# A change to a kernel

A Trainium2 kernel in raw Bass. Each change is traced through the code before it is run; then its result is given, and at the end why.

## The inputs

From the reference program:

~~~python
D_MODEL = 1024
BATCH = 1
SEQ = 256
DEPTH = 1
MEM_LEN = 256
HEAD_DIM = 64
LRU_WIDTH = D_MODEL // 2
LRU_BLOCKS = 8
LRU_BLOCK_W = LRU_WIDTH // LRU_BLOCKS
CONV_W = 4
LRU_C = 8.0
MOBA_HEADS = 4
MOBA_WIDTH = MOBA_HEADS * HEAD_DIM
MOBA_BLOCK = 256
MOBA_TOPK = 3
Q_CHUNK = 128
MEM_HEADS = 4
MEM_WIDTH = MEM_HEADS * HEAD_DIM
MIX_WIDTH = LRU_WIDTH + MOBA_WIDTH + MEM_WIDTH
IN_WIDTH = 2 * LRU_WIDTH + 3 * MOBA_WIDTH + MEM_WIDTH
D_FF = ((8 * D_MODEL // 3 + 127) // 128) * 128
NORM_EPS = 1e-6
DEPTH_2 = 2
CHUNK = 64
Q_BLOCK = 128
EPS = 1e-6
MAX_OFFSET = 4096
HG_HEADS = 4
HG_DK = 128
HG_DV = 128
HG_WIDTH = HG_HEADS * HG_DV
MLA_HEADS = 8
MLA_NOPE = 64
MLA_ROPE = 32
MLA_V = 64
MLA_Q_LORA = 384
MLA_KV_LORA = 256
MLA_DQK = MLA_NOPE + MLA_ROPE
MLA_WIDTH = MLA_HEADS * MLA_V
ROPE_BASE = 10000.0
N_EXPERTS = 16
N_GROUPS = 4
EXPERTS_PER_GROUP = N_EXPERTS // N_GROUPS
TOPK_GROUPS = 1
TOP_K = 2
D_EXPERT = 512
IN_COLS = int(sum(IN_SIZES))
_drawn_inputs = setup_inputs
def setup_inputs(seed=0):
    out = dict(first_inputs(seed))
    for name, value in second_inputs(seed + 1).items():
        if name != "x":
            out[name + "_2"] = value
    return out
def setup_inputs(seed=0):
    import zlib
    import numpy as np
    out = dict(_drawn_inputs(seed))
    spreads = {}
    factors = {'ffn1_norm': 3.167,
     'mix_norm': 4.784,
     'mem_norm': 8.0,
     'lru_a_b': 27.211,
     'lru_x_b': 21.348,
     'moba_q_norm': 6.528,
     'moba_k_norm': 4.124,
     'mem_q_norm': 5.165,
     'mem_k_norm': 8.0,
     'ffn2_norm': 3.191,
     'norm1_g_2': 4.068,
     'hg_lb_logits_2': 4.631,
     'hg_norm_g_2': 29.069,
     'q_norm_g_2': 21.704,
     'kv_norm_g_2': 19.268,
     'final_g_2': 8.724,
     'lru_conv_b': 3.359,
     'norm2_g_2': 8.0,
     'router_bias_2': 8.0}
    for name, (base, spread) in spreads.items():
        noise = np.random.default_rng([zlib.crc32(name.encode()), seed]).standard_normal(out[name].shape)
        drawn = base * np.exp(spread * noise) if base else spread * noise
        out[name] = __import__('jax').numpy.asarray(drawn.astype(out[name].dtype))
    for name, factor in factors.items():
        out[name] = (out[name] * factor).astype(out[name].dtype)
    return out
~~~

## The kernel

This version passes the check below. Parts that the changes do not touch are left out, as marked.

~~~python
from contextlib import ExitStack
import numpy as np
import concourse.bass as bass
from concourse import mybir
F32 = mybir.dt.float32
F32R = mybir.dt.float32r
I32 = mybir.dt.int32
U8 = mybir.dt.uint8
ALU = mybir.AluOpType
ACT = mybir.ActivationFunctionType
AX = mybir.AxisListType
P = 128
SEQ = 256
T = SEQ // P
D = 1024
KC = D // P
EPS = 1e-6
HD = 64
LW = 512
LC = LW // P
LRU_C = 8.0
DFF = 2816
LAYERS = 2
HGH, DK = 4, 128
QL, KVL, ROPE, NOPE, MV = 384, 256, 32, 64, 64
MH = 8
DQK = NOPE + ROPE
# ... lines 28 to 55 left out
def build(nc, a):
    ctx = ExitStack()
    with ctx:
# ... lines 59 to 62 left out
        bank = [ctx.enter_context(nc.psum_tensor(f"bank{i}", [P, 512], F32)) for i in range(8)]
# ... lines 64 to 66 left out
        xn = sb("xn", [P, T, D])
# ... lines 68 to 73 left out
        ident = sb("ident", [P, P])
# ... lines 75 to 83 left out
        stat = sb("stat", [P, 8, 32])
        lbc = sb("lbc", [P, 8, HGH])
        lruc = sb("lruc", [P, 10, LC])
        level_mask = sb("level_mask", [P, 8, P])
        chunk_seg = sb("chunk_seg", [P, HGH * SEQ], U8)
        dist = sb("dist", [P, T, SEQ])
# ... lines 90 to 104 left out
        def view(at, *shape):
            n = int(np.prod(shape))
            assert at + n <= ARENA, (at, shape)
            v = arena[:, at:at + n]
            if len(shape) == 2:
                v = v.rearrange("p (a b) -> p a b", b=shape[1])
            if len(shape) == 3:
                v = v.rearrange("p (a b c) -> p a b c", b=shape[1], c=shape[2])
            if len(shape) == 4:
                v = v.rearrange("p (a b c d) -> p a b c d", b=shape[1], c=shape[2], d=shape[3])
            return v
# ... lines 116 to 123 left out
        hT_lo = rounded("hT_lo", 14336, KC, SEQ)
# ... lines 125 to 129 left out
        abrow = view(17664, LAYERS, P)
        mixT = view(0, KC, SEQ)
# ... lines 132 to 147 stand in the diff
        li = view(22544, LC, SEQ)
        lt = view(2048, LC, SEQ)
        lt2 = view(3072, LC, SEQ)
        gel = view(5120, LC, SEQ)
        lru_w_all = view(24576, 2, LC, P)
# ... lines 153 to 226 left out
        before = view(24096, P)
# ... lines 228 to 244 left out
        two = [b[:, :].rearrange("p (a c) -> p a c", a=2) for b in bank]
# ... lines 246 to 274 left out
        SMALL_IN = 16 * (1 + 3 + 4)
        def col(name, i=0, n=1):
            tile, at, _ = rows[name]
            return pcol[:, tile, at + i:at + i + n]
        stream, place, total = [], {}, 0
# ... lines 280 to 298 left out
        def dense(name, w_in, w_out):
            swiglu_tiles(name, DFF // FB,
                         lambda i, c: cols(w_in, i * (2 * FB) + c * FB, FB),
                         lambda i, c: cols(w_in, i * (2 * FB) + (DFF + c * FB), FB),
                         lambda i, c: rws(w_out, i * (2 * FB) + c * FB, FB // P))
# ... lines 304 to 310 stand in the diff
        dense("ffn2", a["ffn2_w_in"][0], a["ffn2_w_out"][0])
        for l in range(LAYERS):
            w2 = a["w_in_2"][l]
# ... lines 314 to 340 left out
        tiles_used = sem("tiles_used")
        ada_full = [sem(f"ada_full{n}") for n in range(2)]
        block = ctx.enter_context(nc.Block())
        def slot_view(pos, kind):
            w = ring[:, pos % RING, :]
            if kind == 3 * QL:
                return w[:, 0:3 * QL].rearrange("p (k n) -> p k n", k=3)
# ... lines 348 to 354 stand in the diff
            pe=(("gathered", KC), ("pos_turned", 2), ("pos_bc", NE // 2), ("w_psum", NE), ("m_hidT", NE), ("scattered", NE), ("put_round", len(QUARTER))),
# ... lines 356 to 366 left out
            return 6 * WIDE.index(e) + FIRST.index(kind)
# ... lines 368 to 374 stand in the diff
        split_tiles = w_in_tiles + layer_tiles[0] + layer_tiles[1]
        split_no = {name: j for j, name in enumerate(split_tiles)}
        own_hi = [f"w_out{n}.{l}" for l in range(LAYERS) for n in range(2)]
        hi_turn = {name: j % 2 for j, name in enumerate((z for z in split_tiles if z not in own_hi), 1)}
# ... lines 379 to 387 left out
        def _(sp):
            sp.dma_start(x[:, :, :], a["x"][0].rearrange("(t p) d -> p t d", p=P)).then_inc(s["x_in"], 16)
            sp.wait_ge(s["zeroed"], 1)
# ... lines 391 to 405 left out
            for entry in stream:
# ... lines 407 to 410 left out
                if len(entry) == 4:
                    _, gate, up, down = entry
# ... lines 413 to 450 left out
                _, n, gate, up, down = entry
# ... lines 452 to 491 left out
        def _(pool):
            done = [0]
            def link(ins):
                done[0] += 1
                ins.then_inc(s["pool_chain"], 1)
                pool.wait_ge(s["pool_chain"], done[0])
# ... lines 498 to 517 left out
            inv = np.float32(10000.0) ** (-np.arange(16, dtype=np.float32) / np.float32(16))
# ... lines 519 to 578 left out
        def _(act):
            A = act.activation
            def used(name):
                pos = place[name[0]] + name[1] if isinstance(name, tuple) else place[name]
                act.wait_ge(tiles_used, pos + 1)
# ... lines 584 to 613 left out
            def root(run):
                act.wait_ge(s["ms"], run)
                A(stat[:, 2, :], stat[:, 1, :], ACT.Sqrt).then_inc(s["root"], 1)
# ... lines 617 to 654 left out
            def split(name, after=None, halves=(0, 1)):
                pos, j = place[name], split_no[name]
                act.wait_ge(ring_full[pos % RING], 16 * (pos // RING + 1))
                used(after or split_tiles[j - 2])
                for half in halves:
                    c = slice(half * TILE // 2, (half + 1) * TILE // 2)
                    A(mix_hi(name)[:, c], ring[:, pos % RING, c], ACT.Copy).then_inc(s["mix_hi"], 1)
# ... lines 662 to 669 left out
                def split(i, q):
                    act.wait_ge(ring_full[(pos0 + q) % RING], 16 * i + 16 * ((pos0 + q) // RING + 1))
                    if q >= 2:
                        act.wait_ge(tiles_used, RING * i + (pos0 + q - 1))
                    for half in range(2):
                        c = slice(half * TILE // 2, (half + 1) * TILE // 2)
                        A(w_hi[:, q % 2, c], ring[:, (pos0 + q) % RING, c], ACT.Copy).then_inc(s["w_hi"], 1)
                def silu(i, c):
                    p = c % 2
                    act.wait_ge(tiles_used, RING * i + (pos0 + ffn_pos(n, "gate", c) + 1))
# ... lines 680 to 704 left out
            def sparse(l):
# ... lines 706 to 718 left out
                def expert_input(k):
                    act.wait_ge(s["gathered"], KC * l + k + 1)
                    A(xg[:, k, 0:2 * SEQ], IN_BANK[k][:, :], ACT.Identity, scale=modp[:, 1, k:k + 1],
                      bias=modp[:, 0, k:k + 1]).then_inc(s["xg_act"], 1)
# ... lines 723 to 805 left out
            def softmax_exp(event, run, src, dst, rows_, scale):
                act.wait_ge(s[event], run)
                for r in rows_:
                    ins = A(dst[:, r, :], src(r), ACT.Exp, bias=stat[:, 4, r:r + 1], scale=scale,
                            accum_out=stat[:, 5, r:r + 1])
# ... lines 811 to 813 left out
            act.wait_ge(s["zeroed"], 1)
# ... lines 815 to 821 left out
            roots = iter(range(1, 100))
            act.wait_ge(s["x_in"], 16)
            A(xn[:, 0, :], x[:, 0, :], ACT.Square, scale=D ** -0.5, accum_out=stat[:, 0, 0:1]).then_inc(s["sq"], 4)
# ... lines 825 to 833 left out
            act.wait_ge(s["zeroed"], 3)
            A(ccol[:, :], col("c", 0, KC), ACT.Silu).then_inc(s["csilu"], 1)
            n1 = DFF // FB
            ffn("ffn1", n1, 0, lambda: root(mem_root))
            for k in range(KC):
                if k % 2 == 0:
                    act.wait_ge(s["xnT"], 4 + k // 2 + 1)
                ins = A(memT[:, k, :], bank[4 + k // 2][:, (k % 2) * SEQ:(k % 2 + 1) * SEQ], ACT.Copy, scale=col("mem", k))
                if k % 2:
                    ins.then_inc(s["memT"], 1)
            norm()
# ... lines 845 to 908 stand in the diff
            norm()
            turn_parts(4, gain("ffn2"))
            ffn("ffn2", n1, n1)
            for l in range(LAYERS):
# ... lines 913 to 927 left out
                if l == 0:
                    act.wait_ge(s["ada_turned"], 3)
                    A(ada_rows, bank[3][:, :], ACT.Copy).then_inc(s["ada_rows"], 1)
# ... lines 931 to 955 left out
                def gate_out(n, src):
                    used(f"gates{n}.{l}")
                    A(G[:, :, n // 4, (n % 4) * FB:(n % 4 + 1) * FB],
                      src[:, :].rearrange("p (t c) -> p t c", t=T), ACT.Tanh, scale=0.5).then_inc(s["gates"], 1)
# ... lines 960 to 974 left out
                for n, L in enumerate(LEVELS):
# ... lines 976 to 1002 left out
                    elif n < 7:
                        act.wait_ge(s["mla_max"], 3 * l + n - 3)
                        for h in (range(MH), range(4), range(4, MH))[n - 4]:
                            p_, r = (p_first, h) if n == 4 else (p_second, MH + h)
                            ins = A(p_[:, h, :], p_[:, h, :], ACT.Exp, bias=stat[:, 4, r:r + 1],
                                    scale=DQK ** -0.5, accum_out=stat[:, 5, r:r + 1])
# ... lines 1009 to 1052 left out
        def _(pe):
            mm, tr = pe.matmul, pe.transpose
# ... lines 1055 to 1087 left out
            def by_feature(name, out, x_lo, turned=None):
                w = mix_parts(name)
                h_parts = (hT_hi, x_lo)
                order = [(j, k) for j in range(2) for k in range(KC)]
                if turned is not None:
                    order = [(j, k) for k in range(KC) for j in range(2)]
                for j, k in order:
                    if turned is not None and j == 0 and k % 2 == 0:
                        pe.wait_ge(s["hT_lo"], 4 * turned + k // 2 + 1)
                    for m, (wp, hp) in enumerate(PARTS):
                        ins = mm(out[:, j * SEQ:(j + 1) * SEQ], w[wp][:, k, j * P:(j + 1) * P], h_parts[hp][:, k, :],
                                 start=k == 0 and m == 0 and (turned is None or j == 0), stop=k == KC - 1 and m == 2,
                                 skip_group_check=turned is not None)
                ins.then_inc(tiles_used, 1)
            def by_token(name, out, x_lo):
                w = mix_parts(name)
                h_parts = (hT_hi, x_lo)
                for t in range(T):
                    for k in range(KC):
                        for m, (hp, wp) in enumerate(PARTS):
                            ins = mm(out[:, t * FB:(t + 1) * FB], h_parts[hp][:, k, t * P:(t + 1) * P], w[wp][:, k, :],
                                     start=k == 0 and m == 0, stop=k == KC - 1 and m == 2)
                ins.then_inc(tiles_used, 1)
# ... lines 1111 to 1145 left out
            def rows_product(pos, lhs, out, start, stop, i=0, by_quarter=False):
                landed(pos, i)
                w = slot_view(pos, 1024)
                for t, half in QUARTERS:
                    for kk in range(2):
                        ins = mm(out[2 * t + half][:, :], lhs[:, kk, t * P:(t + 1) * P],
                                 w[:, kk, half * 512:(half + 1) * 512],
                                 start=start and kk == 0, stop=stop and kk == 1)
                    if by_quarter and (t, half) != QUARTERS[-1]:
                        ins.then_inc(s["acc_quarter"], 1)
                ins.then_inc(tiles_used, 1)
# ... lines 1157 to 1443 left out
            pe.wait_ge(s["ident"], 1)
# ... lines 1445 to 1459 left out
            mem_product("mem_kv0", bank[1])
            pe.wait_ge(s["x"], 4)
            mem_product("mem_kv1", bank[2])
# ... lines 1463 to 1540 stand in the diff
            ffn("ffn2", n1, n1, 2)
            for l in range(LAYERS):
                run = l + 1
                turn()
                by_feature(f"proj0.{l}", bank[0], hT_lo_l, turned=3 + l)
                by_feature(f"proj1.{l}", bank[1], hT_lo_l)
                if l == 0:
                    ada_sums(1, bank[3])
                by_feature(f"proj6.{l}", bank[2], hT_lo_l)
# ... lines 1550 to 1592 left out
                def mla_scores(part):
                    for h in (range(MH), range(4), range(4, MH))[part]:
                        t, keys = (1, SEQ) if part else (0, P)
# ... lines 1596 to 1697 left out
                for n in range(4):
                    pe.wait_ge(s["mT_dve"], 4 * l + n + 1)
                    rows_parts(f"w_out{n}.{l}", [z[:, 2 * n:2 * n + 2, :] for z in mT_parts], acc, n == 0, n == 3,
                               by_quarter=n == 3)
# ... lines 1702 to 1712 left out
                pe.wait_ge(s["small_loads"], SMALL_IN)
# ... lines 1714 to 1756 left out
        def _(v):
            done = [0]
            def link(ins):
                done[0] += 1
                ins.then_inc(s["dve_chain"], 1)
                v.wait_ge(s["dve_chain"], done[0])
            ts, tt, stt, cp = v.tensor_scalar, v.tensor_tensor, v.scalar_tensor_tensor, v.tensor_copy
            M, AD = ALU.mult, ALU.add
# ... lines 1765 to 1781 stand in the diff
            as_rows = lambda z: z.rearrange("p t (h k q) -> p (t h) q k", h=2, k=4)
            def mean_square(t):
                squares[0] += 1
                roots[0] += 1
                v.wait_ge(s["sq"], 2 * squares[0])
                stt(stat[:, 2, t:t + 1], stat[:, 0, t:t + 1], EPS, stat[:, 1, t:t + 1], AD, AD).then_inc(s["ms"], 1)
            def scale_of(t):
                ms, root, inv, fix = [stat[:, n, t:t + 1] for n in (2, 3, 4, 6)]
                v.wait_ge(s["root"], roots[0])
                link(v.reciprocal(inv, root))
# ... lines 1792 to 1794 left out
                tt(inv, inv, fix, M).then_inc(s["inv"], 1)
                v.wait_ge(s["inv"], invs[0])
                c = slice(0, 512)
                ts(xn[:, t, c], x[:, t, c], inv, None, M).then_inc(s["xn"], 1)
# ... lines 1799 to 1839 left out
            def turn_parts(run, turned, scale, ks=range(KC)):
                for k in ks:
# ... lines 1842 to 1845 left out
                    if k % 2:
                        ins.then_inc(s["hT_lo"], 1)
            def turn_parts_biased(turned, scale, bias):
                for k in range(0, KC, 2):
# ... lines 1850 to 1856 left out
                    ins.then_inc(s["hT_lo"], 1)
            def split(name, halves=(0, 1)):
                pos, j = place[name], split_no[name]
                for half in halves:
                    v.wait_ge(s["mix_hi"], 2 * j + half + 1)
                    c = slice(half * TILE // 2, (half + 1) * TILE // 2)
                    ins = tt(w_lo[:, pos % RING, c], ring[:, pos % RING, c], mix_hi(name)[:, c].bitcast(F32), ALU.subtract)
                if halves[-1]:
                    ins.then_inc(s["mix_lo"], 1)
# ... lines 1866 to 1874 left out
                def split(i, q):
                    for half in range(2):
                        v.wait_ge(s["w_hi"], 2 * RING * i + (2 * (3 * base + q) + half + 1))
                        c = slice(half * TILE // 2, (half + 1) * TILE // 2)
                        slot = (pos0 + q) % RING
                        ins = tt(w_lo[:, slot, c], ring[:, slot, c], w_hi[:, q % 2, c].bitcast(F32), ALU.subtract)
                    ins.then_inc(s["w_lo"], 1)
# ... lines 1882 to 2027 left out
            def add_to_x(scale, whole_done, out=acc, behind_first=lambda half: None):
                for t, half in ((0, 0), (0, 1), (1, 0), (1, 1)):
# ... lines 2030 to 2035 left out
                    stt(xs, out[2 * t + half][:, :], scale, xs, M, AD).then_inc(s["x"], 1)
                    if t == 0:
                        behind_first(half)
            def add_gated_to_x(whole_done):
                for t, half in ((0, 0), (0, 1), (1, 0), (1, 1)):
# ... lines 2041 to 2047 left out
                    tt(x[:, t, c], x[:, t, c], xn[:, t, c], AD).then_inc(s["x"], 1)
            def modulation(l):
# ... lines 2050 to 2054 left out
                stt(modc[:, l, 32:40], modc[:, l, 32:40], 1.0, col("n2", 8 * l, 8), AD, M).then_inc(s["mod"], 1)
                v.wait_ge(s["mod"], l + 1)
            def gate_diag(l, c0):
                tt(diag[:, :, :], ident[:, :].unsqueeze(1).broadcast_to([P, KC, P]),
                   modc[:, l, c0:c0 + KC].unsqueeze(2).broadcast_to([P, KC, P]), M).then_inc(s["diag"], 1)
# ... lines 2060 to 2067 left out
            def rope_angles():
                v.wait_ge(s["patterns"], 2)
                v.wait_ge(s["small_loads"], SMALL_IN)
# ... lines 2071 to 2087 left out
                cp(stat[:, 6, 0:1], stat[:, 7, 0:1]).then_inc(s["small_in"], 1)
# ... lines 2089 to 2092 left out
            v.memset(prow[:, :, :], 0.0).then_inc(s["zeroed"], 1)
            v.memset(lru_w_all[:, :, :, :], 0.0).then_inc(s["zeroed"], 1)
            v.memset(row_pick[:, 0:12], 0.0)
            v.memset(row_pick[:, 12:13], 1.0)
            v.memset(row_pick[:, 13:], 0.0).then_inc(s["zeroed"], 1)
# ... lines 2098 to 2103 left out
            cp(pcol[:, :, :].rearrange("p a b -> p (a b)"), bank[0][:, 0:2 * P])
            cp(abcol[:, :, :].rearrange("p a b -> p (a b)"), bank[1][:, 0:LAYERS * 48]).then_inc(s["pcol"], 1)
            v.wait_ge(s["pcol"], 1)
            turn_parts(1, 0, gain("ffn1"))
            def memory_rows():
                v.wait_ge(s["mem_in"], 16)
                normalise(memx, memn).then_inc(s["xn"], 1)
            n1 = DFF // FB
            ffn("ffn1", n1, 0, (memory_rows,))
# ... lines 2113 to 2125 stand in the diff
            l0, l1 = col("lb", 0, 4), col("lb", 4, 4)
            link(tt(lbc[:, 4, :], l0, l1, ALU.max))
            tt(lbc[:, 0, :], l0, lbc[:, 4, :], ALU.subtract)
# ... lines 2129 to 2137 stand in the diff
            link(tt(lbc[:, 3, :], lbc[:, 3, :], lbc[:, 4, :], M))
            link(tt(lbc[:, 5, :], lbc[:, 2, :], lbc[:, 3, :], AD))
            tt(lbc[:, 0, :], lbc[:, 2, :], lbc[:, 2, :], ALU.subtract)
# ... lines 2141 to 2237 stand in the diff
            add_to_x(1.0, lambda: used("w_out1"), MIX_ACC)
# ... lines 2239 to 2242 left out
            add_to_x(0.5, lambda: v.wait_ge(tiles_used, place["ffn2"] + 3 * n1),
                     behind_first=lambda half: split(layer_tiles[0][0], (half,)))
            scale = DK ** -0.5
            v.wait_ge(s["patterns"], 2)
            for l in range(LAYERS):
# ... lines 2248 to 2362 left out
                for n, L in enumerate(LEVELS):
# ... lines 2364 to 2379 left out
                    if 4 <= n < 7:
                        v.wait_ge(s["mla_s"], 3 * l + n - 3)
                        if n == 4:
                            scores, r0 = p_first, 0
# ... lines 2384 to 2597 left out
~~~

## The check

Each version is built for the chip and then run in the instruction-level simulator with its race detector on. The run must end, and the outputs must be finite and agree with the reference within bounds. A version can fail by a data race, a semaphore race, a deadlock, NaN or inf, wrong values, a read of memory that it has not written, or a refusal by the build. The simulator fills memory that was never written with NaN and refuses most reads of bytes that still belong to an earlier tile. The race detector takes semaphore waits and drains, with what follows from them, as order. Queue order serves between TensorE's matmuls and transposes, except in the row-tile case below; on another engine it does not order a compute instruction's write after an earlier compute instruction's read, whatever the distance. It also counts as data races, when nothing orders them, two engines on one PSUM bank and 32-partition quadrant, reads included; two matmuls from different row tiles of one tiling mode into one bank and quadrant; and two Pool instructions in which different Q7 cores both read or both write the same 16 partitions, the cores being counted from each operand's start partition. A wait on an engine's compute instruction covers its earlier compute instructions. Most reads of SBUF or PSUM bytes last written under another tensor's name are refused, padding included.

## Change 1, to the kernel above

~~~diff
--- before.py
+++ after.py
@@ -132,16 +132,19 @@
         memx = view(19456, T, D)
         memn = view(21504, T, D)
         memT = view(19456, KC, SEQ)
-        qk4 = view(6144, 4, 512)
+        W_IN_ORDER = (0, 1, 7, 4, 5, 6, 2, 3)
         qkT = view(8192, 4, 2, SEQ)
         v2 = view(4096, 2, T, 256)
-        att_p = view(11264, 16, SEQ)
+        att_p = (view(12288, 8, SEQ), view(6144, 8, SEQ))
         moba_pT = view(15872, 1536)
         mem_pT = view(17408, 4, T, SEQ)
-        QK_BANK = (bank[1], bank[2], bank[3], bank[6])
-        S_BANK = ((bank[4], bank[5], bank[7], bank[1]), (bank[2], bank[3], bank[6], bank[4]))
-        PT_BANK = ((bank[5], bank[7], bank[1]), (bank[2], bank[3], bank[6], bank[4]))
-        MIX_ACC = (bank[1], bank[2], bank[3], bank[5])
+        QK_IN = (bank[6], bank[7], bank[5], bank[1])
+        QK_BANK = (bank[6], bank[7], bank[1], bank[5])
+        LRU_BANK = (bank[3], bank[4], bank[1], bank[5])
+        S_BANK = ((bank[3], bank[4], bank[6], bank[7]), (bank[1], bank[5], bank[3], bank[4]))
+        PT_BANK = ((bank[7], bank[2], bank[5]), (bank[1], bank[3], bank[4], bank[6]))
+        PV_BANK = (bank[3], bank[1])
+        MIX_ACC = (bank[4], bank[6], bank[2], bank[7])
         xl = view(19456, LC, SEQ + 4)
         xb = view(20496, LC, SEQ)
         lr = view(21520, LC, SEQ)
@@ -304,7 +307,7 @@
         dense("ffn1", a["ffn1_w_in"][0], a["ffn1_w_out"][0])
         for n in range(2):
             tile(f"mem_kv{n}", cols(a["mem_w_kv"][0], n * FB, FB))
-        for n in range(8):
+        for n in W_IN_ORDER:
             tile(f"w_in{n}", cols(a["w_in"][0], n * FB, FB))
         for n in (2, 3, 0, 1):
             tile(f"w_out{n}", rws(a["w_out"][0], n * FB, 2))
@@ -348,7 +351,7 @@
             if kind in (512, 1024):
                 return w.rearrange("p (k n) -> p k n", n=kind)
             return w[:, 0:KC * kind].rearrange("p (k n) -> p k n", k=KC)
-        MIX_STEP = dict(lru_xb=1, qkn=2, qk_dve=3, mem_pT_out=4, lru_m2=5, mix_lru=6)
+        MIX_STEP = dict(mem_qkn=1, lru_xb=2, mem_qk=3, moba_qkn=4, moba_qk=5, mem_pT_out=6, lru_m2=7, mix_lru=8)
         SLOT_COUNTS = dict(
             act=(("xg_act", KC // 2), ("moe_hi", 12 * len(WIDE)), ("pick_own", NE - 1),
                  ("wide_in", len(WIDE)), ("narrow_in", len(NARROW)), ("m_silu", NE), ("m_hid_hi", NE), ("ye_hi", NE), ("pos_out", NE // 2)),
@@ -368,7 +371,7 @@
         def ring_tile(buf, pos, kind):
             w = buf[:, pos % buf.shape[1], :]
             return w.rearrange("p (k n) -> p k n", n=kind)
-        w_in_tiles = [f"w_in{n}" for n in range(8)]
+        w_in_tiles = [f"w_in{n}" for n in W_IN_ORDER]
         TAIL = ("br_b0", "br_b1", "w_out0", "br_a0", "br_a1", "w_out1", "w_out2", "w_out3")
         layer_tiles = [[f"proj{n}.{l}" for n in (0, 1, 6, 7, 2, 3, 4, 5)] + [f"misc{n}.{l}" for n in range(3)]
                        + [f"gates{n}.{l}" for n in range(8)] + [f"{name}.{l}" for name in TAIL] for l in range(LAYERS)]
@@ -845,64 +848,81 @@
             split("w_in0", after=("ffn1", 3 * n1 - 2))
             split("w_in1", after=("ffn1", 3 * n1 - 1))
             turn_parts(3, gain("mix"))
+            rows_ = xn[:, :, :].rearrange("p t d -> p (t d)")
+            def square_piece(w, name):
+                used(name)
+                A(rows_[:, w * 512:(w + 1) * 512], QK_IN[w][:, :], ACT.Square).then_inc(s["qk_sq"], 1)
+            def qk_out(w, run):
+                act.wait_ge(s["qkT"], run)
+                A(qkT[:, w], QK_BANK[w][:, :].rearrange("p (a c) -> p a c", a=2), ACT.Identity, scale=col("heads", w))\
+                    .then_inc(s["qk_act"], 1)
+            square_piece(3, "mem_kv0")
             used("mem_kv1")
             A(v2[:, 1], two[2], ACT.Copy).then_inc(s["v_out"], 1)
-            act.wait_ge(s["zeroed"], 4)
-            for n in range(2):
-                split(f"w_in{2 + n}")
-                ins = A(xl[:, 2 * n:2 * n + 2, 3:3 + SEQ], two[3 + n], ACT.Copy)
-            ins.then_inc(s["xl"], 1)
             act.wait_ge(s["small_in"], 2)
             A(lruc[:, 2, :], lruc[:, 1, :], ACT.Exp, scale=-1.0)
             A(lbc[:, 2, :], lbc[:, 0, :], ACT.Exp)
             A(lbc[:, 3, :], lbc[:, 1, :], ACT.Exp).then_inc(s["small_exp"], 1)
-            split("w_in4")
+            act.wait_ge(s["zeroed"], 4)
+            for n, name in enumerate(("w_in7", "w_in4")):
+                split(name)
+                ins = A(xl[:, 2 * n:2 * n + 2, 3:3 + SEQ], two[3 + n], ACT.Copy)
+            ins.then_inc(s["xl"], 1)
             split("w_in5")
+            square_piece(2, "w_in7")
+            root(next(roots))
             split("w_in6")
-            split("w_in7")
-            for n in range(2):
-                ins = A(gel[:, 2 * n:2 * n + 2, :], two[5 + n], ACT.Gelu_apprx_tanh)
-            ins.then_inc(s["xl"], 1)
-            used("w_in6")
-            A(v2[:, 0], two[2], ACT.Copy).then_inc(s["v_out"], 1)
+            square_piece(0, "w_in4")
+            split("w_in2")
+            square_piece(1, "w_in5")
+            qk_out(2, 1)
             root(next(roots))
             act.wait_ge(s["lru_gates"], 1)
-            for c in range(LC):
-                A(lr[:, c, :], bank[2 + c // 2][:, (c % 2) * SEQ:(c % 2 + 1) * SEQ], ACT.Sigmoid, bias=col("ab", c))
-                ins = A(li[:, c, :], bank[4 + c // 2][:, (c % 2) * SEQ:(c % 2 + 1) * SEQ], ACT.Sigmoid, bias=col("xb", c))
+            for g, gate, bias in ((0, lr, "ab"), (1, li, "xb")):
+                for c in range(LC):
+                    ins = A(gate[:, c, :], LRU_BANK[2 * g + c // 2][:, (c % 2) * SEQ:(c % 2 + 1) * SEQ], ACT.Sigmoid, bias=col(bias, c))
             ins.then_inc(s["lru_ri"], 1)
-            act.wait_ge(s["qkT"], 1)
-            for w in range(2):
-                ins = A(qkT[:, w], QK_BANK[w][:, :].rearrange("p (a c) -> p a c", a=2), ACT.Identity, scale=col("heads", w))
-            ins.then_inc(s["qk_act"], 1)
             act.wait_ge(s["lru_ri"], 1)
             for c in range(LC):
                 A(lt[:, c, :], lr[:, c, :], ACT.Tanh, scale=lruc[:, 9, c:c + 1])
+            used("w_in6")
+            A(v2[:, 0], two[2], ACT.Copy).then_inc(s["v_out"], 1)
+            split("w_in3")
+            qk_out(0, 2)
+            act.wait_ge(s["att_max"], 1)
+            for r in range(8):
+                h, t = r // 2, r % 2
+                ins = A(att_p[1][:, r, :], S_BANK[1][2 * t + h % 2][:, (h // 2) * SEQ:(h // 2 + 1) * SEQ], ACT.Exp,
+                        bias=stat[:, 4, 8 + r:9 + r], scale=HD ** -0.5, accum_out=stat[:, 5, 8 + r:9 + r])
+            ins.then_inc(s["att_exp"], 1)
             for c in range(LC):
                 ins = A(lt2[:, c, :], lr[:, c, :], ACT.Exp, scale=lruc[:, 8, c:c + 1])
             ins.then_inc(s["lru_a"], 1)
-            act.wait_ge(s["att_max"], 1)
-            for r in range(8):
-                keys = SEQ if r % 2 else P
-                ins = A(att_p[:, r, 0:keys], att_p[:, r, 0:keys], ACT.Exp, bias=stat[:, 4, r:r + 1], scale=HD ** -0.5,
-                        accum_out=stat[:, 5, r:r + 1])
-            ins.then_inc(s["att_exp"], 1)
-            act.wait_ge(s["att_max"], 2)
-            for r in range(8, 16):
-                h, t = (r - 8) // 2, r % 2
-                ins = A(att_p[:, r, :], S_BANK[1][2 * t + h % 2][:, (h // 2) * SEQ:(h // 2 + 1) * SEQ], ACT.Exp,
-                        bias=stat[:, 4, r:r + 1], scale=HD ** -0.5, accum_out=stat[:, 5, r:r + 1])
-            ins.then_inc(s["att_exp"], 1)
+            for t in range(T):
+                act.wait_ge(s["att_max"], 2 + t)
+                keys = SEQ if t else P
+                for r in range(t, 8, T):
+                    ins = A(att_p[0][:, r, 0:keys], att_p[0][:, r, 0:keys], ACT.Exp, bias=stat[:, 4, r:r + 1], scale=HD ** -0.5,
+                            accum_out=stat[:, 5, r:r + 1])
+                ins.then_inc(s["att_exp"], 1)
+            used("w_in3")
+            for n, gate_bank in enumerate((two[2], two[5])):
+                ins = A(gel[:, 2 * n:2 * n + 2, :], gate_bank, ACT.Gelu_apprx_tanh)
+            ins.then_inc(s["xl"], 1)
             act.wait_ge(s["att_pT"], 1)
+            for h in range(2):
+                ins = A(mem_pT[:, h].rearrange("p a b -> p (a b)"), PT_BANK[1][h][:, :], ACT.Copy)
+            ins.then_inc(s["pT_out"], 1)
+            act.wait_ge(s["att_pT"], 2)
             for n in range(3):
                 ins = A(moba_pT[:, n * 512:(n + 1) * 512], PT_BANK[0][n][:, :], ACT.Copy)
-            ins.then_inc(s["moba_pT_out"], 1)
+            ins.then_inc(s["pT_out"], 1)
             act.wait_ge(s["att_pv"], 1)
-            A(mixT[:, 4:6, :], PT_BANK[0][0][:, :].rearrange("p (a c) -> p a c", a=2), ACT.Copy)
+            A(mixT[:, 6:8, :], PV_BANK[1][:, :].rearrange("p (a c) -> p a c", a=2), ACT.Copy).then_inc(s["mix_heads"], 1)
             act.wait_ge(s["att_pv"], 2)
-            A(mixT[:, 6:8, :], PT_BANK[1][0][:, :].rearrange("p (a c) -> p a c", a=2), ACT.Copy).then_inc(s["mix_heads"], 1)
+            A(mixT[:, 4:6, :], PV_BANK[0][:, :].rearrange("p (a c) -> p a c", a=2), ACT.Copy).then_inc(s["mix_heads"], 1)
             act.wait_ge(s["mix_step_dve"], MIX_STEP["lru_m2"])
-            A(lt[:, :, :], lt[:, :, :], ACT.Sqrt, scale=2.0).then_inc(s["lru_mult"], 1)
+            A(lt[:, :, :], lt[:, :, :], ACT.Sqrt).then_inc(s["lru_mult"], 1)
             act.wait_ge(s["ada_turned"], 1)
             A(ada_rows, bank[0][:, :], ACT.Copy).then_inc(s["ada_rows"], 1)
             ffn_begin("ffn2")
@@ -1463,78 +1483,89 @@
             turn()
             by_feature("w_in0", bank[3], hT_lo, turned=1)
             by_feature("w_in1", bank[4], hT_lo)
-            by_feature("w_in2", bank[5], hT_lo)
-            by_feature("w_in3", bank[6], hT_lo)
-            by_token("w_in4", bank[7], hT_lo)
-            pe.wait_ge(s["qk_in"], 1)
-            by_token("w_in5", bank[1], hT_lo)
-            pe.wait_ge(s["v_out"], 1)
-            by_token("w_in6", bank[2], hT_lo)
-            pe.wait_ge(s["xl"], 1)
-            by_token("w_in7", bank[3], hT_lo)
-            pe.wait_ge(s["small_loads"], SMALL_IN)
-            pe.wait_ge(s["mix_step_dve"], MIX_STEP["lru_xb"])
-            pe.wait_ge(s["xl"], 2)
-            pe.wait_ge(s["v_out"], 2)
-            pe.wait_ge(s["qk_in"], 2)
-            for g in range(2):
-                for c in range(LC):
-                    ins = mm(bank[2 + 2 * g + c // 2][:, (c % 2) * SEQ:(c % 2 + 1) * SEQ], lru_w_all[:, g, c, :],
-                             xb[:, c, :], start=True, stop=True)
-            ins.then_inc(s["lru_gates"], 1)
-            pe.wait_ge(s["mix_step_dve"], MIX_STEP["qkn"])
-            pe.wait_ge(s["lru_ri"], 1)
+            by_token("w_in7", bank[5], hT_lo)
+            by_token("w_in4", bank[6], hT_lo)
+            by_token("w_in5", bank[7], hT_lo)
             rows_ = xn[:, :, :].rearrange("p t d -> p (t d)")
-            for w in range(4):
-                for pair in range(2):
-                    for t in range(T):
-                        ins = tr(QK_BANK[w][:, pair * SEQ + t * P:pair * SEQ + (t + 1) * P],
-                                 rows_[:, w * 512 + t * 256 + pair * P:w * 512 + t * 256 + (pair + 1) * P], ident[:, :])
-            ins.then_inc(s["qkT"], 1)
-            pe.wait_ge(s["qk_act"], 1)
-            pe.wait_ge(s["mix_step_dve"], MIX_STEP["qk_dve"])
-            for att in range(2):
+            def turn_heads(ws):
+                for w in ws:
+                    for pair in range(2):
+                        for t in range(T):
+                            ins = tr(QK_BANK[w][:, pair * SEQ + t * P:pair * SEQ + (t + 1) * P],
+                                     rows_[:, w * 512 + t * 256 + pair * P:w * 512 + t * 256 + (pair + 1) * P], ident[:, :])
+                ins.then_inc(s["qkT"], 1)
+            def scores(att):
                 for t in range(T):
                     keys = P if att == 0 and t == 0 else SEQ
                     for par in range(2):
-                        if att and t and par:
-                            pe.wait_ge(s["att_bank"], 1)
                         for pair in range(2):
                             ins = mm(S_BANK[att][2 * t + par][:, pair * keys:(pair + 1) * keys],
                                      qkT[par * HD:(par + 1) * HD, 2 * att, pair, t * P:(t + 1) * P],
                                      qkT[par * HD:(par + 1) * HD, 2 * att + 1, pair, 0:keys], start=True, stop=True)
                     ins.then_inc(s["att_s"], 1)
+            pe.wait_ge(s["mix_step_dve"], MIX_STEP["mem_qkn"])
+            turn_heads((2, 3))
+            pe.wait_ge(s["xl"], 1)
+            pe.wait_ge(s["small_loads"], SMALL_IN)
+            pe.wait_ge(s["mix_step_dve"], MIX_STEP["lru_xb"])
+            for g in range(2):
+                if g:
+                    pe.wait_ge(s["qk_act"], 1)
+                    pe.wait_ge(s["mix_step_dve"], MIX_STEP["mem_qk"])
+                for c in range(LC):
+                    ins = mm(LRU_BANK[2 * g + c // 2][:, (c % 2) * SEQ:(c % 2 + 1) * SEQ], lru_w_all[:, g, c, :],
+                             xb[:, c, :], start=True, stop=True)
+            ins.then_inc(s["lru_gates"], 1)
+            pe.wait_ge(s["v_out"], 1)
+            by_token("w_in6", bank[2], hT_lo)
+            pe.wait_ge(s["lru_ri"], 1)
+            scores(1)
+            pe.wait_ge(s["mix_step_dve"], MIX_STEP["moba_qkn"])
+            turn_heads((0, 1))
+            pe.wait_ge(s["v_out"], 2)
+            by_feature("w_in2", bank[2], hT_lo)
+            pe.wait_ge(s["qk_act"], 2)
+            pe.wait_ge(s["mix_step_dve"], MIX_STEP["moba_qk"])
+            pe.wait_ge(s["att_exp"], 1)
+            scores(0)
+            by_feature("w_in3", bank[5], hT_lo)
             pe.wait_ge(s["att_p"], 1)
-            for c in range(12):
-                h, (t, kb) = c // 3, ((0, 0), (1, 0), (1, 1))[c % 3]
-                ins = tr(PT_BANK[0][c // 4][:, (c % 4) * P:(c % 4 + 1) * P], att_p[:, 2 * h + t, kb * P:(kb + 1) * P], ident[:, :])
-            ins.then_inc(s["att_pT"], 1)
-            pe.wait_ge(s["att_p"], 2)
+            pe.wait_ge(s["att_bank"], 2)
             for h in range(4):
                 for t in range(T):
                     for kb in range(T):
                         ins = tr(PT_BANK[1][h][:, kb * SEQ + t * P:kb * SEQ + (t + 1) * P],
-                                 att_p[:, 8 + 2 * h + t, kb * P:(kb + 1) * P], ident[:, :])
+                                 att_p[1][:, 2 * h + t, kb * P:(kb + 1) * P], ident[:, :])
             ins.then_inc(s["att_pT"], 1)
-            pe.wait_ge(s["moba_pT_out"], 1)
-            for h in range(4):
-                o = (h % 2) * HD
-                out = PT_BANK[0][0][o:o + HD, (h // 2) * SEQ:(h // 2 + 1) * SEQ]
-                mm(out, v2[:, 0, 0, h * HD:(h + 1) * HD], moba_pT[:, 3 * h * P:(3 * h + 2) * P], start=True, stop=False)
-                ins = mm(out[:, P:SEQ], v2[:, 0, 1, h * HD:(h + 1) * HD], moba_pT[:, (3 * h + 2) * P:(3 * h + 3) * P], start=False, stop=True)
-            ins.then_inc(s["att_pv"], 1)
+            pe.wait_ge(s["att_p"], 2)
+            pe.wait_ge(s["xl"], 2)
+            for c in range(12):
+                h, (t, kb) = c // 3, ((0, 0), (1, 0), (1, 1))[c % 3]
+                ins = tr(PT_BANK[0][c // 4][:, (c % 4) * P:(c % 4 + 1) * P], att_p[0][:, 2 * h + t, kb * P:(kb + 1) * P], ident[:, :])
+            ins.then_inc(s["att_pT"], 1)
+            pe.wait_ge(s["pT_out"], 1)
             pe.wait_ge(s["mix_step_dve"], MIX_STEP["mem_pT_out"])
             for h in range(4):
                 for kb in range(T):
                     o = (h % 2) * HD
-                    ins = mm(PT_BANK[1][0][o:o + HD, (h // 2) * SEQ:(h // 2 + 1) * SEQ],
+                    ins = mm(PV_BANK[1][o:o + HD, (h // 2) * SEQ:(h // 2 + 1) * SEQ],
                              v2[:, 1, kb, h * HD:(h + 1) * HD], mem_pT[:, h, kb, :], start=kb == 0, stop=kb == T - 1)
             ins.then_inc(s["att_pv"], 1)
-            pe.wait_ge(s["mix_heads"], 1)
-            for n in (2, 3, 0, 1):
+            pe.wait_ge(s["pT_out"], 2)
+            for h in range(4):
+                o = (h % 2) * HD
+                out = PV_BANK[0][o:o + HD, (h // 2) * SEQ:(h // 2 + 1) * SEQ]
+                mm(out, v2[:, 0, 0, h * HD:(h + 1) * HD], moba_pT[:, 3 * h * P:(3 * h + 2) * P], start=True, stop=False)
+                ins = mm(out[:, P:SEQ], v2[:, 0, 1, h * HD:(h + 1) * HD], moba_pT[:, (3 * h + 2) * P:(3 * h + 3) * P], start=False, stop=True)
+            ins.then_inc(s["att_pv"], 1)
+            for n in (3, 2, 0, 1):
+                if n == 3:
+                    pe.wait_ge(s["mix_heads"], 1)
+                if n == 2:
+                    pe.wait_ge(s["mix_heads"], 2)
                 if n == 0:
                     pe.wait_ge(s["mix_step_dve"], MIX_STEP["mix_lru"])
-                rows_product(place[f"w_out{n}"], mixT[:, 2 * n:2 * n + 2, :], MIX_ACC, n == 2, n == 1, by_quarter=n == 1)
+                rows_product(place[f"w_out{n}"], mixT[:, 2 * n:2 * n + 2, :], MIX_ACC, n == 3, n == 1, by_quarter=n == 1)
             ada_turn(0, bank[0])
             turn()
             pe.wait_ge(s["mod"], 1)
@@ -1765,17 +1796,18 @@
             def used(name):
                 v.wait_ge(tiles_used, place[name] + 1)
             roots = [0]
-            def inverse_root(n, width, meanwhile=None):
+            def inverse_root(n, width, meanwhile=None, first=0):
+                sums, mean, root, inv, fix = [stat[:, q, first:first + n] for q in (0, 1, 2, 3, 6)]
                 roots[0] += 1
-                ts(stat[:, 1, 0:n], stat[:, 0, 0:n], 1.0 / width, EPS, M, AD).then_inc(s["ms"], 1)
+                ts(mean, sums, 1.0 / width, EPS, M, AD).then_inc(s["ms"], 1)
                 if meanwhile:
                     meanwhile()
                 v.wait_ge(s["root"], roots[0])
-                link(v.reciprocal(stat[:, 3, 0:n], stat[:, 2, 0:n]))
-                link(tt(stat[:, 6, 0:n], stat[:, 3, 0:n], stat[:, 3, 0:n], M))
-                link(tt(stat[:, 6, 0:n], stat[:, 6, 0:n], stat[:, 1, 0:n], M))
-                link(ts(stat[:, 6, 0:n], stat[:, 6, 0:n], -0.5, 1.5, M, AD))
-                link(tt(stat[:, 3, 0:n], stat[:, 3, 0:n], stat[:, 6, 0:n], M))
+                link(v.reciprocal(inv, root))
+                link(tt(fix, inv, inv, M))
+                link(tt(fix, fix, mean, M))
+                link(ts(fix, fix, -0.5, 1.5, M, AD))
+                link(tt(inv, inv, fix, M))
             squares = [0]
             invs = [0]
             by_row = lambda z: z.rearrange("p t (h q k) -> p (t h) q k", h=2, k=4)
@@ -2113,13 +2145,9 @@
             add_to_x(0.5, lambda: v.wait_ge(tiles_used, place["ffn1"] + 3 * n1))
             both_scales()
             split("w_in0")
-            used("mem_kv0")
-            cp(qk4[:, 3, :], bank[1][:, :]).then_inc(s["qk_in"], 1)
             split("w_in1")
             turn_parts(3, 1, gain("mix"))
-            used("mem_kv1")
             v.memset(xl[:, :, 0:3], 0.0).then_inc(s["zeroed"], 1)
-            split("w_in2")
             link(tt(group_sum[:, :], ident[:, 0:NE], ident[:, 32:32 + NE], AD))
             link(tt(group_sum[:, :], group_sum[:, :], ident[:, 64:64 + NE], AD))
             tt(group_sum[:, :], group_sum[:, :], ident[:, 96:96 + NE], AD).then_inc(s["small_in"], 1)
@@ -2129,9 +2157,61 @@
             tt(lbc[:, 1, :], l1, lbc[:, 4, :], ALU.subtract)
             link(ts(lruc[:, 0, :], col("lam", 0, 4), -1.0, None, M))
             tt(lruc[:, 1, :], lruc[:, 0, :], col("lam", 0, 4), ALU.max).then_inc(s["small_in"], 1)
-            split("w_in3")
+            rows_ = xn[:, :, :].rearrange("p t d -> p (t d)")
+            by_head = lambda w: rows_[:, w * 512:(w + 1) * 512].rearrange("p (r c) -> p r c", c=HD)
+            def sum_squares(w, n):
+                v.wait_ge(s["qk_sq"], n)
+                return v.tensor_reduce(stat[:, 0, 8 * w:8 * w + 8], by_head(w), AX.X, AD)
+            def scale_heads(ws):
+                for w in ws:
+                    ins = tt(by_head(w), QK_IN[w][:, :].rearrange("p (r c) -> p r c", c=HD),
+                             stat[:, 3, 8 * w:8 * w + 8].unsqueeze(2).broadcast_to([P, 8, HD]), M)
+                ins.then_inc(s["mix_step_dve"], 1)
+            def qk_out(w, run):
+                v.wait_ge(s["qkT"], run)
+                ts(qkT[:, w].rearrange("p a b -> p (a b)"), QK_BANK[w][:, :], col("heads", w), None, M)\
+                    .then_inc(s["mix_step_dve"], 1)
+            def taps(j):
+                for c in range(LC):
+                    w = col("convw", 4 * j + c)
+                    if j == 0:
+                        ins = ts(xb[:, c, :], xl[:, c, 0:SEQ], w, col("convb", c), M, AD)
+                    else:
+                        ins = stt(xb[:, c, :], xl[:, c, j:j + SEQ], w, xb[:, c, :], M, AD)
+                if j < 3:
+                    link(ins)
+                else:
+                    ins.then_inc(s["mix_step_dve"], 1)
+            sum_squares(3, 1)
+            split("w_in7")
+            v.wait_ge(s["small_exp"], 1)
+            link(ts(lruc[:, 3, :], lruc[:, 2, :], 2.0, None, AD))
+            link(v.reciprocal(lruc[:, 3, :], lruc[:, 3, :]))
+            link(tt(lruc[:, 3, :], lruc[:, 2, :], lruc[:, 3, :], M))
+            link(tt(lruc[:, 4, :], lruc[:, 3, :], lruc[:, 3, :], M))
+            link(ts(lruc[:, 5, :], lruc[:, 4, :], 1.0 / 21, None, M))
+            for n in range(19, 2, -2):
+                link(stt(lruc[:, 5, :], lruc[:, 5, :], 1.0 / n, lruc[:, 4, :], AD, M))
+            link(stt(lruc[:, 6, :], lruc[:, 5, :], 1.0, lruc[:, 3, :], AD, M))
+            link(ts(lruc[:, 7, :], lruc[:, 0, :], 0.0, None, ALU.max))
+            link(stt(lruc[:, 5, :], lruc[:, 6, :], 2.0, lruc[:, 7, :], M, AD))
+            ts(lruc[:, 8, :], lruc[:, 5, :], -LRU_C, None, M)
+            link(ts(lruc[:, 9, :], lruc[:, 5, :], LRU_C, None, M))
             split("w_in4")
-            v.wait_ge(s["small_exp"], 1)
+            v.wait_ge(s["xl"], 1)
+            taps(0)
+            taps(1)
+            split("w_in5")
+            link(sum_squares(2, 2))
+            inverse_root(16, HD, lambda: taps(2), first=16)
+            scale_heads((2, 3))
+            taps(3)
+            split("w_in6")
+            sum_squares(0, 3)
+            qk_out(3, 1)
+            link(sum_squares(1, 4))
+            inverse_root(16, HD, lambda: split("w_in2"))
+            scale_heads((0, 1))
             link(tt(lbc[:, 4, :], lbc[:, 2, :], lbc[:, 3, :], AD))
             link(v.reciprocal(lbc[:, 4, :], lbc[:, 4, :]))
             tt(lbc[:, 2, :], lbc[:, 2, :], lbc[:, 4, :], M)
@@ -2141,97 +2221,58 @@
             link(tt(lbc[:, 1, :], lbc[:, 5, :], lbc[:, 2, :], ALU.subtract))
             for l in range(LAYERS):
                 link(ts(lbc[:, 6 + l, :], lbc[:, l, :], -1.0, 1.0, M, AD))
-            split("w_in5")
-            link(ts(lruc[:, 3, :], lruc[:, 2, :], 2.0, None, AD))
-            link(v.reciprocal(lruc[:, 3, :], lruc[:, 3, :]))
-            link(tt(lruc[:, 3, :], lruc[:, 2, :], lruc[:, 3, :], M))
-            link(tt(lruc[:, 4, :], lruc[:, 3, :], lruc[:, 3, :], M))
-            link(ts(lruc[:, 5, :], lruc[:, 4, :], 1.0 / 21, None, M))
-            split("w_in6")
-            for n in range(19, 2, -2):
-                link(stt(lruc[:, 5, :], lruc[:, 5, :], 1.0 / n, lruc[:, 4, :], AD, M))
-            link(stt(lruc[:, 6, :], lruc[:, 5, :], 1.0, lruc[:, 3, :], AD, M))
-            link(ts(lruc[:, 7, :], lruc[:, 0, :], 0.0, None, ALU.max))
-            link(stt(lruc[:, 5, :], lruc[:, 6, :], 2.0, lruc[:, 7, :], M, AD))
-            ts(lruc[:, 8, :], lruc[:, 5, :], -LRU_C, None, M)
-            link(ts(lruc[:, 9, :], lruc[:, 5, :], LRU_C, None, M))
-            split("w_in7")
-            v.wait_ge(s["xl"], 1)
-            for j in range(4):
-                for c in range(LC):
-                    w = col("convw", 4 * j + c)
-                    if j == 0:
-                        ins = ts(xb[:, c, :], xl[:, c, 0:SEQ], w, col("convb", c), M, AD)
-                    else:
-                        ins = stt(xb[:, c, :], xl[:, c, j:j + SEQ], w, xb[:, c, :], M, AD)
-                if j < 3:
-                    link(ins)
-            ins.then_inc(s["mix_step_dve"], 1)
-            used("w_in4")
-            cp(qk4[:, 0, :], bank[7][:, :])
-            used("w_in5")
-            cp(qk4[:, 1, :], bank[1][:, :])
-            used("w_in7")
-            cp(qk4[:, 2, :], bank[3][:, :]).then_inc(s["qk_in"], 1)
-            v.wait_ge(s["qk_in"], 2)
-            rows_ = xn[:, :, :].rearrange("p t d -> p (t d)")
-            qk_flat = qk4[:, :, :].rearrange("p w c -> p (w c)")
-            link(tt(rows_, qk_flat, qk_flat, M))
-            link(v.tensor_reduce(stat[:, 0, 0:32], rows_.rearrange("p (r c) -> p r c", c=HD), AX.X, AD))
-            inverse_root(32, HD)
-            tt(rows_.rearrange("p (r c) -> p r c", c=HD), qk_flat.rearrange("p (r c) -> p r c", c=HD),
-               stat[:, 3, 0:32].unsqueeze(2).broadcast_to([P, 32, HD]), M).then_inc(s["mix_step_dve"], 1)
-            v.wait_ge(s["qkT"], 1)
-            for w in range(2, 4):
-                ins = ts(qkT[:, w].rearrange("p a b -> p (a b)"), QK_BANK[w][:, :], col("heads", w), None, M)
-            ins.then_inc(s["mix_step_dve"], 1)
             for t in range(T):
                 v.wait_ge(s["att_s"], t + 1)
+                for par in range(2):
+                    for pair in range(2):
+                        r = 8 + 2 * (2 * pair + par) + t
+                        ins = v.tensor_reduce(stat[:, 7, r:r + 1], S_BANK[1][2 * t + par][:, pair * SEQ:(pair + 1) * SEQ], AX.X, ALU.max)
+            link(ins)
+            ts(stat[:, 4, 8:16], stat[:, 7, 8:16], -HD ** -0.5, None, M).then_inc(s["att_max"], 1)
+            qk_out(1, 2)
+            split("w_in3")
+            v.wait_ge(s["att_exp"], 1)
+            link(v.reciprocal(stat[:, 6, 8:16], stat[:, 5, 8:16]))
+            for r in range(8):
+                ins = ts(att_p[1][:, r, :], att_p[1][:, r, :], stat[:, 6, 8 + r:9 + r], None, M)
+            ins.then_inc(s["att_p"], 1)
+            by_t = att_p[0].rearrange("p (h t) c -> p h t c", t=T)
+            neg_top, sums, top, inv_sum = [stat[:, n, 0:8].rearrange("p (h t) -> p h t", t=T) for n in (4, 5, 7, 6)]
+            for t in range(T):
+                v.wait_ge(s["att_s"], 3 + t)
                 keys = SEQ if t else P
                 for h in range(4):
                     slope = 2.0 ** (-8.0 * (h + 1) / 4)
-                    ins = stt(att_p[:, 2 * h + t, 0:keys], dist[:, t, 0:keys], -slope / HD ** -0.5,
+                    ins = stt(by_t[:, h, t, 0:keys], dist[:, t, 0:keys], -slope / HD ** -0.5,
                               S_BANK[0][2 * t + h % 2][:, (h // 2) * keys:(h // 2 + 1) * keys], M, AD)
                 ins.then_inc(s["att_bank"], 1)
-            v.wait_ge(s["att_bank"], 2)
-            by_t = att_p[:, 0:8, :].rearrange("p (h t) c -> p h t c", t=T)
-            top = stat[:, 7, 0:8].rearrange("p (h t) -> p h t", t=T)
-            v.tensor_reduce(top[:, :, 0:1], by_t[:, :, 0, 0:P], AX.X, ALU.max)
-            link(v.tensor_reduce(top[:, :, 1:2], by_t[:, :, 1, :], AX.X, ALU.max))
-            ts(stat[:, 4, 0:8], stat[:, 7, 0:8], -HD ** -0.5, None, M).then_inc(s["att_max"], 1)
-            v.wait_ge(s["att_s"], 4)
+                v.wait_ge(s["att_bank"], t + 1)
+                link(v.tensor_reduce(top[:, :, t:t + 1], by_t[:, :, t, 0:keys], AX.X, ALU.max))
+                ts(neg_top[:, :, t], top[:, :, t], -HD ** -0.5, None, M).then_inc(s["att_max"], 1)
             for t in range(T):
-                for par in range(2):
-                    for pair in range(2):
-                        h = 2 * pair + par
-                        ins = v.tensor_reduce(stat[:, 7, 8 + 2 * h + t:9 + 2 * h + t],
-                                              S_BANK[1][2 * t + par][:, pair * SEQ:(pair + 1) * SEQ], AX.X, ALU.max)
-            link(ins)
-            ts(stat[:, 4, 8:16], stat[:, 7, 8:16], -HD ** -0.5, None, M).then_inc(s["att_max"], 1)
-            for att in range(2):
-                v.wait_ge(s["att_exp"], att + 1)
-                link(v.reciprocal(stat[:, 6, 8 * att:8 * att + 8], stat[:, 5, 8 * att:8 * att + 8]))
-                for r in range(8 * att, 8 * att + 8):
-                    keys = SEQ if r % 2 or att else P
-                    ins = ts(att_p[:, r, 0:keys], att_p[:, r, 0:keys], stat[:, 6, r:r + 1], None, M)
-                ins.then_inc(s["att_p"], 1)
-            v.wait_ge(s["att_pT"], 2)
-            for h in range(4):
+                v.wait_ge(s["att_exp"], 2 + t)
+                keys = SEQ if t else P
+                link(v.reciprocal(inv_sum[:, :, t], sums[:, :, t]))
+                for h in range(4):
+                    ins = ts(by_t[:, h, t, 0:keys], by_t[:, h, t, 0:keys], inv_sum[:, h, t:t + 1], None, M)
+            ins.then_inc(s["att_p"], 1)
+            v.wait_ge(s["att_pT"], 1)
+            for h in range(2, 4):
                 ins = cp(mem_pT[:, h].rearrange("p a b -> p (a b)"), PT_BANK[1][h][:, :])
             ins.then_inc(s["mix_step_dve"], 1)
             v.wait_ge(s["lru_a"], 1)
             sc = small_a[:, :, :].rearrange("p a b -> p (a b)")
             lt_flat = lt[:, :, :].rearrange("p c s -> p (c s)")
-            link(ts(sc, lt_flat, 1.0, None, AD))
-            link(v.reciprocal(sc, sc))
-            link(tt(sc, sc, lt_flat, M))
+            a_flat = lt2[:, :, :].rearrange("p c s -> p (c s)")
+            link(tt(sc, a_flat, a_flat, M))
+            link(stt(sc, sc, 1.0, lt_flat, AD, M))
             ts(lt_flat, sc, 1.0e-30, None, ALU.max).then_inc(s["mix_step_dve"], 1)
             v.wait_ge(s["lru_mult"], 1)
             v.memset(lt[:, :, 0:1], 1.0)
             v.memset(lt2[:, :, 0:1], 0.0)
             link(tt(li[:, :, :], li[:, :, :], xb[:, :, :], M))
             link(tt(li[:, :, :], li[:, :, :], lt[:, :, :], M))
-            link(v.tensor_tensor_scan(lt_flat, lt2[:, :, :].rearrange("p c s -> p (c s)"),
+            link(v.tensor_tensor_scan(lt_flat, a_flat,
                                       li[:, :, :].rearrange("p c s -> p (c s)"), 0.0, M, AD))
             tt(mixT[:, 0:4, :], lt[:, :, :], gel[:, :, :], M).then_inc(s["mix_step_dve"], 1)
             ffn_begin("ffn2", n1)
~~~

### Trace

1. Hunks in order.
- Views and bank tables: `W_IN_ORDER`; `att_p` becomes two views (12288 and 6144, 2048 words each); `qk4` goes; `QK_IN`, `QK_BANK`, `LRU_BANK`, `S_BANK`, `PT_BANK`, `PV_BANK`, `MIX_ACC` are new or renumbered.
- Stream: `w_in` tiles follow `W_IN_ORDER`. The loop `for n in (2, 3, 0, 1)` for `w_out` is context, unchanged.
- `MIX_STEP`: eight steps. `w_in_tiles` follows `W_IN_ORDER`.
- ACT: squares of q/k pieces, two roots, new order of exps and copies; semaphores `qk_sq`, `qk_act`, `att_exp`, `pT_out`, `mix_heads`.
- PE: new order of products and transposes; `w_out` loop becomes `(3, 2, 0, 1)`.
- DVE: `inverse_root` takes `first`; copies to `qk4` go; new order of splits, taps, softmax and LRU.

2. Do the `w_in` tiles keep one order everywhere? PE consumes 0, 1, 7, 4, 5, 6, 2, 3. ACT and DVE split in that order, and `split_no` and `place` are built from it. ACT's `used(after or split_tiles[j - 2])` gives w_in7 → w_in0, w_in4 → w_in1, w_in3 → w_in6, so the two `mix_hi` buffers alternate safely. Closed.

3. Does DVE reach the `MIX_STEP` counts? In program order: `scale_heads((2, 3))` 1, `taps(3)` 2, `qk_out(3, 1)` 3, `scale_heads((0, 1))` 4, `qk_out(1, 2)` 5, mem_pT copy 6, the max with 1.0e-30 gives 7, the mixT product 8. These equal the dictionary.

4. The removed `used("mem_kv1")` stood before `v.memset(xl[:, :, 0:3], 0.0)`, and xl (19456) lies on memT. Is the memset now unordered with mem_kv1's reads? PE issues `mem_product("mem_kv1", bank[2])` before `turn()`, and DVE's `turn_parts(3, 1, ...)` consumes those transposes before the memset. A wait on a later PE instruction covers the earlier product. The wait itself stands in left-out lines of `turn_parts`, but its data dependence needs it.

5. Early banks. Bank 1 holds mem_kv0: ACT squares it, DVE waits `qk_sq` 1 and scales it, then PE waits step 1 and transposes w=2 into it. Bank 5 (w_in7) goes the same way behind `qk_sq` 2. LRU banks 3 and 4 wait `xl` 1; banks 1 and 5 wait `qk_act` 1 and step 3. `scores(1)` writes 1, 5, 3, 4 after `lru_ri` 1. Its two row tiles (par 0 and 1) use different banks. No conflict here.

6. Roots: ACT's `root` handles all 32 columns of stat row 1, while `inverse_root` now writes 16. On the second run columns 16:32 are recomputed; DVE's reciprocal of those was linked before the second `ms`, so the ACT rewrite is ordered after it. The initial writer of the other columns is left out, though `root` also read the whole row in the earlier memory norm. `sum_squares(3, 1)` is covered by the later `link(sum_squares(2, 2))`. Closed on the printed lines.

7. Is there a cycle around `scores(0)`? PE waits `qk_act` 2, step 5 and `att_exp` 1. DVE reaches step 5 after `att_s` 2, which `scores(1)` supplies. ACT reaches `qk_out(0, 2)` after `split("w_in3")`, which needs only w_in6 used, and `att_exp` 1 needs `att_max` 1, which DVE gives before `qk_out(1, 2)`. DVE's `split("w_in3")` follows ACT's. No cycle.

8. Banks for the second half. `scores(0)` writes 3, 4, 6, 7: 3 and 4 are freed by `att_exp` 1, 6 and 7 by `qk_act` 2 and step 5. w_in3 takes bank 5, freed by `att_exp` 1. `PT_BANK[1]` (1, 3, 4, 6) waits `att_bank` 2; `PT_BANK[0]` (7, 2, 5) waits `xl` 2, set after both gelu reads. PV banks 1 and 3 wait `pT_out` 1 and 2. `MIX_ACC` 4 and 6 are freed by step 6, 2 and 7 by `pT_out` 2. Closed.

9. Arena: `att_p[0]` is 12288–14336 and hT_lo starts at 14336, so w_in3 may still read hT_lo while DVE fills `att_p[0]`. The place of hT_hi is left out. `moba_pT` (15872–17408) overlaps hT_lo, but ACT writes it after `att_pT` 2, which follows w_in3 on PE.

10. Arithmetic of the LRU: with lt = tanh(x) and lt2 = exp(-x), (lt2² + 1)·lt = 1 − exp(−2x), equal to the old 2t/(1+t). Dropping `scale=2.0` matches. Softmax rows use r = 2h + t on both engines, and `att_max` 2 and 3 meet `att_exp` 2 and 3. Values agree.

11. Now `w_out`. The stream still lays tiles in the order 2, 3, 0, 1. Let p = `place["w_out2"]`; then w_out3 is p+1, w_out0 p+2, w_out1 p+3. PE now runs `for n in (3, 2, 0, 1)`: it waits `mix_heads` 1, consumes slot (p+1) % RING, then increments `tiles_used`. The counter does not name a tile: before this product it was p, and after it is p+1. By the convention in `used` (`act.wait_ge(tiles_used, pos + 1)`), p+1 means that tile p has been consumed. Tile p is w_out2, which PE has not read.

12. Who acts on that value? The SP refill of a ring slot must wait for the tile formerly in it. Its loop (`for entry in stream:` onward) is partly left out, but `pos % RING`, `16 * (pos // RING + 1)` and the consumers' waits on `tiles_used` show a ring counted by position. Tile p+RING reuses slot p % RING, so its gate is the count p+1. ffn2's 33 tiles follow w_out1, so such a refill exists.

13. Trip by hand: w_out3's last matmul sets `tiles_used` to p+1. SP may then start the DMA into slot p % RING. PE meanwhile waits for `mix_heads` 2 (the moba copy to mixT) and then, in `rows_product(place["w_out2"], ...)`, reads that slot through `slot_view` in eight matmuls. `landed` waits for the earlier arrival of w_out2 and does not hold back the refill. No semaphore carries w_out2's reads to the DMA. In the old order 2, 3 the count p+1 did follow w_out2's reads. The Trainium skill's "DMA: Bandwidth & Descriptors" page says any semaphore wait happens on the issuing sequencer before dispatch, so once the wait passes nothing delays the write.

14. Later positions: w_out2 brings the count to p+2, by which time tile p+1 is also used, so from there count and position agree. Only slot p is exposed, and only for the span of w_out2's product. The final waits, `used("w_out1")` and ffn2's, still hold. The fault is no hang. If the refill lands first w_out2's weights are also wrong, but the unordered pair is met first.

15. Weighing: the bank tables, counters and LRU algebra close. The fault is the swap of w_out3 and w_out2 on PE against an unchanged stream order. It frees w_out2's ring slot before it is read. An unordered DMA write against TensorE reads of the same SBUF bytes is a data race whatever the timing. The remaining doubt is the left-out SP wait, which could be later than the slot's own count. The forecast is a data race on the weight ring.

Verdict before the run: it fails with a data race (chance of passing: 12 in 100).

### Result

The version failed with a data race.

~~~text
RaceCondition: Single-core race (core 0)
WRITE(sb_ring) without proper synchronization with prior op READ(sb_ring) which is PE instruction #1909, but this WRITE is only synchronized with PE instructions through #1904. The current op is SDMA packets on HWDGE queue of SP (qSPDynamicHW) engines 0,1,2,3,4,5,6,7,8,9,10,11,12,13,14,15 (#81 on engine 0).
Prior Instruction I-4289 :  PE Matmult out=[dt.float32@bank2_set:[[512, 128], [1, 512]]] in=[dt.float32@sb_ring_set+2048:[[12288, 128], [1, 512]], dt.float32@sb_arena_set+1152:[[27200, 128], [1, 128]]] start_tensor_calc=False stop_tensor_calc=False tile_size=(128, 128) tile_position=(0, 0) 
Current Instruction I-236 :  SP DMACopy wait:S[tiles_used]>=44 out=[dt.float32@sb_ring_set+2048:[[12288, 128], [256, 8], [1, 256]]] in=[dt.float32@in_ffn2_w_in_set+256:[[5632, 128], [720896, 8], [1, 256]]] queue=qSPDynamicHW mode=Copy oob_is_err=True cce_op=AluOpType.bypass single_packet=False ant_dge_precooked=True  update:S[ring_full1]+=16
~~~

## Trying a fix

Step 11's swap is the fault: w_out2 is position 33 + 2 + 8 = 43, slot 43 % 6 = 1, offset 2048. DMA I-236 waits `tiles_used` 44, reached by w_out3; I-4289 still reads w_out2. Stream order must become 3, 2, 0, 1, keeping PE's earlier mem product.

~~~diff
--- before.py
+++ after.py
@@ -310,5 +310,5 @@
         for n in W_IN_ORDER:
             tile(f"w_in{n}", cols(a["w_in"][0], n * FB, FB))
-        for n in (2, 3, 0, 1):
+        for n in (3, 2, 0, 1):
             tile(f"w_out{n}", rws(a["w_out"][0], n * FB, 2))
         dense("ffn2", a["ffn2_w_in"][0], a["ffn2_w_out"][0])
~~~

With w_out3 at position 43 and w_out2 at 44, counts 44 and 45 each follow the reads of the slot they free. `place` resolves both by name, w_out1 stays last, so counts and ring space do not change. The main risk is a fault hidden behind the stopped run: the new `MIX_ACC` banks 4, 6, 2, 7 are read by DVE near `turn()` and ffn2, whose bank use is left out. Passing is likely. Chance of passing: 82 in 100.

The patched version passed the check.

The run confirms the reorder in the simulator; the patched version was not run on a chip. The patch cures the fault: each count again follows the reads of the slot that it frees, with no wait added and the early w_out3 product kept. It gives up nothing of the change. Taking PE's order back to 2, 3 would also mend it, but would put the mem product second again. The pass also shows no race on the new `MIX_ACC` banks, the risk that the forecast named from left-out lines.

## Why change 1 failed

The rule is that `tiles_used` counts finished tiles without naming them, so it frees the right slot only while PE consumes tiles in the order in which the stream lays them. That comes from `ins.then_inc(tiles_used, 1)` against the position in `pos % RING`. Before the change both loops ran 2, 3, 0, 1, and this alone protected w_out2's reads.

On a chip the same exposure exists: the DMA page says SDMA engines do not wait on semaphores, so nothing stops the refill replacing unread weights (not run).

The trace in hindsight. The forecast was right; steps 11 to 13 decided it. Two side statements are false. Step 7: "which needs only w_in6 used"; the ACT `split` also has `act.wait_ge(ring_full[pos % RING], ...)`, though no cycle follows from it. Step 14: "only for the span of w_out2's product"; the window opens at w_out3's increment and includes the wait for `mix_heads` 2, as step 13 itself has it. Step 12 rested on the left-out SP wait; the printed wait in the message settles that doubt. Steps 4, 6 and 9 also leaned on left-out lines (`turn_parts`, the earlier memory norm, the place of hT_hi). The patched version's pass clears those in the simulator only.

To carry over. When a change reorders the consumer of a ring whose slots are freed by a bare count such as `tiles_used`, check, position by position, that the producer's stream order was changed to match, or that another wait keeps each refill behind the reads of the tile that it replaces.
